# A change to a kernel

A Trainium2 kernel in raw Bass. Each change is traced through the code before it is run; then its result is given, and at the end why.

## The inputs

From the reference program:

~~~python
D_MODEL = 1024
BATCH = 1
SEQ = 512
DEPTH = 2
F32 = jnp.float32
N_BRANCH = 4
ROPE_THETA = 500000.0
NORM_EPS = 1e-6
Q_BLOCK = 128
NEG_INF = -1e30
GDN_HEADS = 4
GDN_DK = 64
GDN_DV = 64
GDN_CONV = 4
GDN_CHUNK = 64
MLA_HEADS = 4
MLA_Q_LORA = 256
MLA_KV_LORA = 128
MLA_NOPE = 64
MLA_ROPE = 32
MLA_DV = 64
RWKV_HEADS = 4
RWKV_DH = 64
RWKV_DECAY_LORA = 64
RWKV_AAA_LORA = 64
RWKV_GATE_LORA = 128
RWKV_GN_EPS = 64e-5
DSA_HEADS = 4
DSA_DH = 64
IDX_HEADS = 8
IDX_DH = 64
IDX_TOPK_MAX = 256
D_FF = 4 * D_MODEL
GDN_QKV = 2 * GDN_HEADS * GDN_DK + GDN_HEADS * GDN_DV
GDN_SPLITS = (GDN_QKV, GDN_HEADS, GDN_HEADS, GDN_HEADS * GDN_DV)
MLA_SPLITS = (MLA_Q_LORA, MLA_KV_LORA, MLA_ROPE)
RWKV_W = RWKV_HEADS * RWKV_DH
RWKV_SPLITS = (RWKV_W, RWKV_W, RWKV_W, RWKV_DECAY_LORA, RWKV_AAA_LORA, RWKV_GATE_LORA)
DSA_W = DSA_HEADS * DSA_DH
DSA_SPLITS = (IDX_HEADS * IDX_DH, IDX_DH, IDX_HEADS, DSA_W, DSA_W, DSA_W)
GATE_SPLITS = (D_MODEL,) * N_BRANCH
~~~

The reference program's inputs, by name, type and shape:

~~~text
x: float32 [1, 512, 1024]
positions: int32 [1, 512]
mix_norm_g: float32 [2, 1024]
w_in: float32 [2, 1024, 7920]
gdn_conv_w: float32 [2, 4, 768]
gdn_a_log: float32 [2, 4]
gdn_dt_bias: float32 [2, 4]
gdn_norm_g: float32 [2, 64]
mla_q_norm_g: float32 [2, 256]
mla_kv_norm_g: float32 [2, 128]
mla_w_uq: float32 [2, 256, 384]
mla_w_ukv: float32 [2, 128, 512]
rwkv_mu: float32 [2, 1024]
rwkv_w0: float32 [2, 256]
rwkv_w_w2: float32 [2, 64, 256]
rwkv_a0: float32 [2, 256]
rwkv_w_a2: float32 [2, 64, 256]
rwkv_w_g2: float32 [2, 128, 256]
rwkv_k_k: float32 [2, 256]
rwkv_k_a: float32 [2, 256]
rwkv_r_k: float32 [2, 4, 64]
rwkv_ln_w: float32 [2, 256]
rwkv_ln_b: float32 [2, 256]
w_out_gdn: float32 [2, 256, 1024]
w_out_mla: float32 [2, 256, 1024]
w_out_rwkv: float32 [2, 256, 1024]
w_out_dsa: float32 [2, 256, 1024]
w_o: float32 [2, 1024, 1024]
mlp_norm_g: float32 [2, 1024]
w_up: float32 [2, 1024, 4096]
w_down: float32 [2, 4096, 1024]
final_norm_g: float32 [1024]
~~~

## The kernel

This version passes the check below. Parts that the changes do not touch are left out, as marked.

~~~python
from contextlib import ExitStack
from itertools import chain
import numpy as np
import concourse.bass as bass
from concourse import mybir
ALU = mybir.AluOpType
ACT = mybir.ActivationFunctionType
F32 = mybir.dt.float32
F32R = mybir.dt.float32r
I32 = mybir.dt.int32
AX_X = mybir.AxisListType.X
P = 128
T = 512
D = 1024
L = 2
KT = D // P
TT = T // P
C = 64
NC = T // C
H = 4
M = TT * H
# ... lines 22 to 30 left out
LEVELS = (8, 16, 32)
BLOCK = 8
# ... lines 33 to 62 left out
def _constants():
# ... lines 64 to 73 left out
    half = lambda a: np.asarray(a, np.float32)[np.arange(P) % C, :C]
# ... lines 75 to 113 left out
    at, cols = 0, []
# ... lines 115 to 119 left out
    return np.ascontiguousarray(np.concatenate(cols, axis=1))
# ... lines 121 to 130 left out
def build(nc, x_in, pos_in, wstream, par_in, const_in, tabs, x_dram, out):
    ctx = ExitStack()
    with ctx:
# ... lines 134 to 158 left out
        with nc.sbuf_tensor("arena", [P, AQ * T], F32) as arena:
            pass
        parts = sb("parts", [P, 4, KT, T], F32R)
        def ar(q, shape, at=0):
            n = int(np.prod(shape))
            v = arena[:, q * T + at:q * T + at + n]
            if len(shape) == 1:
                return v
            names = " ".join("abcd"[:len(shape)])
            return v.rearrange(f"p ({names}) -> p {names}", **{k: s for k, s in zip("abcd", shape)})
        xT = ar(AQ - KT, (KT, T))
        def cst(name):
            a, w = CONST[name]
            return consts[:, a:a + w]
# ... lines 173 to 178 left out
        S, per, before, key = {}, {}, {}, {}
# ... lines 180 to 189 left out
        a_full = sem("a_full")
        f_full = sem("f_full")
        v_full = sem("v_full")
# ... lines 193 to 208 left out
        for name, n in (
            ("split_hi", NU), ("split_lo", NU),
            ("n_sq", 16), ("n_acc", 14), ("n_var", 2), ("n_rec", 1), ("n_rs", 1), ("n_g", 8), ("n_hi", 16), ("n_h", 16),
# ... lines 212 to 218 stand in the diff
            ("g_l2s", 1), ("g_qk", 1), ("g_t1", 1), ("g_sp", 1), ("g_t2", 1), ("g_g", 2), ("g_feat", 6), ("g_gc", 1),
            ("g_row", 2), ("g_d", 2), ("g_prep", 1),
# ... lines 221 to 233 left out
        def at(l, name, k):
            return l * per[key[name]] + before[name] + k
# ... lines 236 to 241 left out
            def next(self, pool, done, value=None):
                i = self.used[pool] % len(self.pools[pool])
                self.used[pool] += 1
                sem_, emptied = self.reader[pool][i]
                if value is None:
                    self.counts[key[done]] = self.counts.get(key[done], 0) + 1
                    value = self.counts[key[done]]
                self.reader[pool][i] = (S[done], value)
                return self.pools[pool][i], sem_, emptied
# ... lines 251 to 253 left out
            def next(self):
                self.n += 1
                return self.n
            def bank(self):
                return self.banks[(self.n - 1) % len(self.banks)]
        def compact(V, i):
            n = M * BLOCK
            return V["y"].rearrange("p m c -> p (m c)")[:, i * n:(i + 1) * n].rearrange("p (m c) -> p m c", c=BLOCK)
        def of_parity(view, hp):
            return view.rearrange("p (k x) c -> p k x c", x=2)[:, :, hp, :]
        def quarter(i):
            return slice(i * C, (i + 1) * C)
# ... lines 266 to 268 left out
        R = dict(
            rw=ar(0, (4, T + 1)), rm=ar(9, (8, T)), sw=ar(5, (2, T)), cs=ar(7, (2, T)), a=ar(35, (2, T)), g=ar(29, (2, T)),
            p=ar(17, (2, T)), pi=ar(19, (2, T)), pe=ar(21, (2, T)), kk=ar(23, (2, T)), tmp=ar(25, (2, T)),
            rt=ar(27, (2, T)), et=ar(0, (2, T)), bd=ar(31, (2, T)), kd=ar(33, (2, T)),
            bh=ar(39, (2, T)), kh=ar(41, (2, T)), bon=ar(43, (2, T)),
            e_tok=ar(17, (TT, 256)), b_tok=ar(19, (TT, 256)), k_tok=ar(21, (TT, 256)), v_tokz=ar(23, (TT, 2, 256)),
            u=ar(9, (M, C)), ark=ar(5, (M, C)), arb=ar(7, (M, C)), akk=ar(11, (M, C)),
            x=ar(35, (M, C)), y=ar(37, (M, C)), t=ar(15, (M, C)),
            wt=ar(13, (2, T)), y1=ar(15, (TT, 256)), up=ar(17, (TT, 256)), o=ar(9, (2, T)), sq=ar(11, (2, T)),
        )
        G = dict(
            g_of=gsm[:, 4, :].unsqueeze(2).to_broadcast([P, M, C]),
            ci=mg[:, 0:6, :], zi=mg[:, 4:6, :], co=ar(31, (6, T)), z=ar(13, (2, T)), sig=ar(37, (6, T)), sq=ar(0, (4, T)), rs=ar(37, (4, T)),
            egc=ar(15, (2, T)), ers=ar(17, (2, T)), beta=ar(19, (2, T)), kb=ar(0, (2, T)), rt=ar(2, (2, T)), et=ar(4, (2, T)),
            bh=ar(21, (2, T)), vb=ar(23, (2, T)), d=ar(7, (M, C)), u=ar(37, (M, C)), arb=ar(39, (M, C)),
            e_tok=ar(15, (TT, 256)), v_tok=ar(19, (TT, 256)), b_tok=ar(17, (TT, 256)),
            x=ar(25, (M, C)), y=ar(27, (M, C)), t=ar(29, (M, C)),
            wt=ar(0, (2, T)), up=ar(4, (TT, 256)), o=ar(7, (2, T)), sq2=ar(9, (2, T)),
            g_wide=ar(41, (M * C,)), b_wide=ar(43, (M * C,)),
# ... lines 288 to 314 left out
        def _(sp):
            sp.dma_start(consts[:, 0:2 * P], const_in[:, 0:2 * P]).then_inc(const_here, 16)
            for half in range(2):
                cols = slice(half * D // 2, (half + 1) * D // 2)
                sp.dma_start(xin[:, :, cols], x_in.rearrange("(t p) d -> p t d", p=P)[:, :, cols]).then_inc(x_here[half], 16)
# ... lines 320 to 348 left out
        def _(pool):
            pool.dma_start(par[:], par_in[0]).then_inc(par_here, 16)
            for g in range(L * NU):
                l, u = divmod(g, NU)
                pool.wait_ge(S["split_hi"], g + 1)
                for half in range(2):
                    ks = slice(4 * half, 4 * half + 4)
                    raw = ring[:, g % RING, ks, :]
                    ins = nc.gpsimd.tensor_tensor(w_lo[:, g % SPLIT, ks, :], raw, w_hi[:, g % SPLIT, ks, :].bitcast(F32), ALU.subtract)
# ... lines 358 to 374 left out
        def _(pe):
# ... lines 376 to 384 left out
            def split_product(g, b, hi, lo, sem_name=None, k0=0, between=None):
                s = g % SPLIT
                for k in range(KT):
                    if sem_name:
# ... lines 389 to 396 stand in the diff
                return ins
            def feat_group(want, l, hi, lo, pool, done, sem_name=None, k0=0):
# ... lines 399 to 402 left out
            def mean_square(l):
# ... lines 404 to 406 left out
                mm(b[:], cst("ones"), sums[1], start=True, stop=True).then_inc(v_full, 1)
# ... lines 408 to 421 left out
            def gate(l, br, m, between=None):
                g = begin_unit(("merge", br, m), l)
                b, reader, emptied = banks.next("a", "mg_sig")
                pe.wait_ge(reader, emptied)
                split_product(g, b, h_hi, h_lo, between=between).then_inc(a_full, 1)
                return merges_to(g)
            def gates(l, br, i):
                return [gate(l, br, 2 * i), gate(l, br, 2 * i + 1)]
            def merge(l, br, slot, i, output=None):
                numbers = gates(l, br, i)
# ... lines 432 to 490 left out
            def pair_matrices(lhs, rhs, x):
                b0, reader, emptied = banks.next("v", x + "_mat")
                pe.wait_ge(reader, emptied)
                b1, reader, emptied = banks.next("v", x + "_mat")
                pe.wait_ge(reader, emptied)
                for k in range(TT * 2):
                    t, f = divmod(k, 2)
                    for p_ in range(2):
                        cols = quarter(2 * t + p_)
                        last0 = mm(b0[quarter(p_), k * C:(k + 1) * C], lhs[0:C, f, cols], rhs[0:C, f, cols], start=True, stop=True)
                        last1 = mm(b1[quarter(p_), k * C:(k + 1) * C], lhs[C:P, f, cols], rhs[C:P, f, cols], start=True, stop=True)
                last0.then_inc(v_full, 1)
                last1.then_inc(v_full, 1)
            def chunk_products(pool, done, half, lhs, rhs):
                b, reader, emptied = banks.next(pool, done)
                pe.wait_ge(reader, emptied)
                for k in range(M // 2):
                    m = half * M // 2 + k
                    for p_ in range(2):
                        ins = mm(b[quarter(p_), k * C:(k + 1) * C], lhs[quarter(p_), m, :], rhs(m, p_), start=True, stop=True)
                ins.then_inc(v_full if pool == "v" else a_full, 1)
            def spread_rows(l, x, V):
                b, reader, emptied = banks.next("v", x + "_e")
                pe.wait_ge(reader, emptied)
                pe.wait_ge(S[x + "_uc"], at(l, x + "_uc", 1))
                uc, at_ = compact(V, 0), 0
                for k in range(BLOCK - 1):
                    n = M * (BLOCK - 1 - k)
# ... lines 519 to 560 stand in the diff
                for c in range(NC):
                    t, par_ = divmod(c, 2)
                    rows = slice(par_ * C, (par_ + 1) * C)
                    if c:
                        pe.wait_ge(S[x + "_s"], at(l, x + "_s", c))
                    b0, reader, emptied = banks.next("v", x + "_ws")
                    pe.wait_ge(reader, emptied)
                    b1, reader, emptied = banks.next("v", x + "_ws")
                    pe.wait_ge(reader, emptied)
                    for f in range(2):
                        last0 = mm(b0[rows, quarter(f)], V["wt"][0:C, f, c * C:(c + 1) * C], state[0:C, f, :], start=True, stop=True)
                        last1 = mm(b1[rows, quarter(f)], V["wt"][C:P, f, c * C:(c + 1) * C], state[C:P, f, :], start=True, stop=True)
                    last0.then_inc(v_full, 1)
                    last1.then_inc(v_full, 1)
# ... lines 575 to 580 left out
                    cols = [slice(h * C, (h + 1) * C) for h in range(H)]
# ... lines 582 to 607 left out
            def block_sums(l, need, k, src, tiles, done, pool="v"):
                pe.wait_ge(S[need], at(l, need, k))
                for i in range(tiles):
                    b, reader, emptied = banks.next(pool, done)
                    pe.wait_ge(reader, emptied)
                    mm(b[:], cst("blocks"), src[:, i, :], start=True, stop=True).then_inc(a_full if pool == "a" else v_full, 1)
            def attention(l, x, scores, fill):
                V = Dv if x == "d" else Mv
                steps = [(qt, h) for qt in range(TT) for h in range(H)]
                for i in range(len(steps) + 3):
                    if i < len(steps) and i % 2 == 0:
                        qt, h = steps[i]
                        n = (qt + 1) * P
                        b0, reader, emptied = banks.next("v", x + "_ss")
                        pe.wait_ge(reader, emptied)
                        b1, reader, emptied = banks.next("v", x + "_ss")
                        pe.wait_ge(reader, emptied)
                        last0, last1 = scores(b0[:, 0:n], b1[:, 0:n], h // 2, slice(qt * P, n), slice(0, n))
                        last0.then_inc(v_full, 1)
                        last1.then_inc(v_full, 1)
# ... lines 628 to 656 left out
            for l in range(L):
# ... lines 658 to 705 left out
                for t in range(TT):
                    ins = nc.tensor.transpose(b[:, t * P:(t + 1) * P], misc[:, 1, t * P:(t + 1) * P], cst("ident"))
# ... lines 708 to 712 left out
                pe.wait_ge(S["r_feat"], at(l, "r_feat", 4))
                pair_matrices(R["bd"], R["et"], "r")
# ... lines 715 to 728 stand in the diff
                block_sums(l, "r_o", NC, R["o"], 2, "r_mean")
                numbers.append(gate(l, 2, 1))
                block_sums(l, "r_sq2", 1, R["sq"], 2, "r_gv", "a")
                more = [gate(l, 2, 2)]
                block_sums(l, "g_sq", 1, G["sq"], 4, "g_l2", "a")
                more.append(gate(l, 2, 3))
                pe.wait_ge(S["r_out"], at(l, "r_out", 1))
                merge_outputs(0, numbers)
# ... lines 737 to 749 left out
                mm(b[:, 0:M], cst("upto"), gsm[:, 4, :], start=True, stop=True).then_inc(v_full, 1)
                for half in range(2):
                    chunk_products("v", "g_row", half, G["g_of"], lambda m, p_: cst("upto")[quarter(p_), quarter(p_)])
                merge(l, 2, 0, 2)
                numbers = [gate(l, 2, 6)]
                pe.wait_ge(S["g_prep"], at(l, "g_prep", 1))
                pair_matrices(G["co"][:, 2:4, :], G["kb"], "g")
# ... lines 757 to 765 stand in the diff
                scan(l, "g", G, lambda: next(pieces))
                index_steps = iter([(qt, f) for qt in range(1, TT) for f in range(4)])
                def index_pair():
                    qt, f = next(index_steps)
                    n = (qt + 1) * P
                    b0, reader, emptied = banks.next("a", "d_sc")
                    pe.wait_ge(reader, emptied)
                    b1, reader, emptied = banks.next("a", "d_sc")
                    pe.wait_ge(reader, emptied)
                    mm(b0[:, 0:n], Dv["iq"][0:C, f, qt * P:n], Dv["ik"][0:C, 0:n], start=True, stop=True).then_inc(a_full, 1)
                    mm(b1[:, 0:n], Dv["iq"][C:P, f, qt * P:n], Dv["ik"][C:P, 0:n], start=True, stop=True).then_inc(a_full, 1)
                for i in range(2, 10):
# ... lines 778 to 780 left out
                    if i == 3:
                        for nm in ("dup", "dup_rot"):
                            b, reader, emptied = banks.next("v", "d_ik")
                            pe.wait_ge(reader, emptied)
                            mm(b[:], cst(nm), misc[:, 1, :], start=True, stop=True).then_inc(v_full, 1)
                    for j in () if i == 2 else (0, 1) if i == 3 else (i - 2,):
# ... lines 787 to 790 left out
                        mm(b[:], cst("rot_d"), src, start=True, stop=True).then_inc(v_full, 1)
# ... lines 792 to 804 left out
                def indexed_merge(i):
                    numbers = []
# ... lines 807 to 823 left out
                mm(b[:], cst("ones"), Mv["sq"][:, 2, :], start=True, stop=True).then_inc(a_full, 1)
# ... lines 825 to 832 left out
                for nm in ("rep_m", "rep_rot"):
                    b, reader, emptied = banks.next("v", "m_krb")
                    pe.wait_ge(reader, emptied)
                    mm(b[:], cst(nm)[64:96, :], misc[64:96, 1, :], start=True, stop=True).then_inc(v_full, 1)
# ... lines 837 to 843 left out
                mm(b[:], cst("rot_q"), Mv["q"][:, 2, :], start=True, stop=True).then_inc(v_full, 1)
# ... lines 845 to 856 left out
                numbers = []
# ... lines 858 to 873 left out
                numbers = []
# ... lines 875 to 910 left out
        def _(act):
            act_fn = nc.scalar.activation
            filled = Filled(bank_a)
# ... lines 914 to 926 stand in the diff
                        act.wait_ge(a_full, filled.next())
                        b = filled.bank()
                        if nm == "v_tokz":
                            for p in range(2):
                                rows = slice(p * C, (p + 1) * C)
                                last = act_fn(V[nm][rows, 2 * half:2 * half + 2, p, :],
                                              b[rows, :].rearrange("p (t n) -> p t n", n=256), ACT.Copy)
                        else:
# ... lines 935 to 949 stand in the diff
                    b = filled.bank()
                    act_fn(V["o"][:, :, c * C:(c + 1) * C], b[:, 0:P].rearrange("p (f n) -> p f n", n=C), ACT.Copy).then_inc(S[x + "_o"], 1)
                    fill(c)
# ... lines 953 to 963 left out
            def piecewise_sig(l, i):
                if i in GATE_STEPS and GATE_STEPS.index(i) % 6 == 5:
# ... lines 966 to 969 left out
                    act_fn(sg[:, n % GATES, :], filled_f.bank()[:], ACT.Copy).then_inc(S["mg_raw"], 1)
# ... lines 971 to 978 left out
            def split_next():
                g = units[0]
                if g < L * NU:
                    act.wait_ge(w_here[g % RING], 16 * (g // RING + 1))
                    act_fn(w_hi[:, g % SPLIT, :, :], ring[:, g % RING, :, :],
                           ACT.Copy).then_inc(S["split_hi"], 1)
# ... lines 985 to 989 left out
            def take_tokens(m):
                act.wait_ge(a_full, filled.next())
                b = filled.bank()
                act_fn(xout[:, :, m * P:(m + 1) * P], b[:].rearrange("p (t n) -> p t n", n=P), ACT.Copy).then_inc(S["o_tok"], 1)
            def norm_root(l, parts=True):
                act.wait_ge(S["n_rec"], at(l, "n_rec", 1))
                act_fn(root, root, ACT.Sqrt).then_inc(S["n_rs"], 1)
                if parts:
                    for k in range(KT):
                        act.wait_ge(S["n_g"], at(l, "n_g", k + 1))
                        act_fn(h_hi[:, k, :], mg[:, k, :], ACT.Copy).then_inc(S["n_hi"], 1)
            def attention(l, x, V, slot, fill):
                steps = [(qt, h) for qt in range(TT) for h in range(H)]
                for i in range(len(steps) + 3):
# ... lines 1004 to 1009 left out
                    if 2 <= i < len(steps) + 2:
# ... lines 1011 to 1014 left out
                        act_fn(V["pt"][:, j % 4, 0:qt + 1, :], b[:, 0:(qt + 1) * P].rearrange("p (k n) -> p k n", n=P), ACT.Copy).then_inc(S[x + "_pt"], 1)
                    if i >= 4 and i % 2 == 0:
# ... lines 1017 to 1019 left out
                        act_fn(yo[:, slot, h // 2, qt * P:(qt + 1) * P], b[:, 0:P], ACT.Copy).then_inc(S[x + "_y"], 1)
                    fill(i)
            def inverse_roots(dst, scales, eps, sums, roots):
                for i, scale in enumerate(scales):
                    act.wait_ge(a_full, filled.next())
                    b = filled.bank()
                    act_fn(dst[:, i, :], b[:], ACT.Ln, scale=scale, bias=cst(eps)).then_inc(S[sums], 1)
                act.wait_ge(S[sums], sums_done(sums, len(scales)))
                act_fn(dst, dst, ACT.Exp, scale=-0.5).then_inc(S[roots], 1)
# ... lines 1029 to 1039 left out
            for l in range(L):
                norm_root(l)
                if l == 0:
                    for i in range(2):
                        act.wait_ge(S["tab_arg"], i + 1)
                        act_fn(POS["sin"][:, i, :], POS["red"][:, i, :], ACT.Sin)
                        act_fn(POS["cos"][:, i, :], POS["red"][:, i, :], ACT.Sin, scale=0.5).then_inc(S["tab_sin"], 1)
                def take_rw(i):
# ... lines 1048 to 1051 left out
                    act_fn(R["rw"][:, i % 4, 1:T + 1], b[:], ACT.Copy).then_inc(S["r_in"], 1)
                    split_next()
                def take_low_rank(name, bias):
                    for f in range(2):
# ... lines 1056 to 1059 left out
                        else:
                            act_fn(R[name][:, f, :], b[:], ACT.Copy).then_inc(S["r_lora"], 1)
# ... lines 1062 to 1079 left out
                act_fn(R["p"], R["cs"], ACT.Exp, scale=-DECAY).then_inc(S["r_dec"], 1)
                act_fn(R["pi"], R["cs"], ACT.Exp, scale=DECAY).then_inc(S["r_dec"], 1)
                act.wait_ge(S["r_ex"], at(l, "r_ex", 1))
                act_fn(R["pe"], R["sw"], ACT.Exp, scale=-DECAY).then_inc(S["r_dec"], 1)
                take_rw(7)
                for i in range(2):
                    act.wait_ge(a_full, filled.next())
                    b = filled.bank()
                    act_fn(misc[:, i, :], b[:], ACT.Copy).then_inc(S["misc_in"], 1)
# ... lines 1089 to 1091 left out
                act_fn(ab[:, :, :], b[:].rearrange("p (t n) -> p t n", n=P)[:, :, 96:112], ACT.Copy).then_inc(S["ab_in"], 1)
                for i in range(6):
                    act.wait_ge(a_full, filled.next())
                    b = filled.bank()
                    act_fn(G["ci"][:, i, :], b[:], ACT.Copy).then_inc(S["g_in"], 1)
                    split_next()
                    if i == 3:
                        act_fn(gsm[:, 5, :], ab[:, :, 4:8], ACT.Sigmoid)
                        act.wait_ge(S["g_t1"], at(l, "g_t1", 1))
                        act_fn(gsm[:, 1, :], gsm[:, 1, :], ACT.Exp).then_inc(act_step, 1)
                        act_fn(sml[:, 8:12], pr("a_log"), ACT.Exp).then_inc(S["g_t2"], 1)
                        act.wait_ge(act_step, l + 1)
# ... lines 1104 to 1111 stand in the diff
                        act.wait_ge(f_full, filled_f.next())
                        act.wait_ge(S["g_conv"], at(l, "g_conv", 5 if c == 3 else 6))
                        act_fn(G["zi"][:, c // 4, :], filled_f.bank()[:], ACT.Copy).then_inc(S["g_z"], 1)
# ... lines 1115 to 1126 left out
                for i in range(6):
# ... lines 1128 to 1131 left out
                    act_fn(dst, b[:], ACT.Exp if i < 4 else ACT.Copy).then_inc(S["g_feat"], 1)
                for half in range(2):
                    ms = slice(half * M // 2, (half + 1) * M // 2)
                    act.wait_ge(S["g_row"], at(l, "g_row", half + 1))
                    act_fn(G["d"][:, ms, :], G["d"][:, ms, :], ACT.Exp).then_inc(S["g_d"], 1)
                merge_sig(l)
                merge_sig(l, 1)
# ... lines 1139 to 1145 stand in the diff
                        act.wait_ge(f_full, filled_f.next())
                        act_fn(Dv["iq"][:, c // 4, :], filled_f.bank()[:], ACT.Copy).then_inc(S["d_in"], 1)
                        split_next()
# ... lines 1149 to 1159 left out
                for i in range(2, 10):
# ... lines 1161 to 1164 left out
                    if i < 8:
                        dst = Dv["iq"][:, i, :] if i < 4 else Dv["q"][:, i - 4, :] if i < 6 else Dv["k"][:, i - 6, :]
                        act_fn(dst, b[:], ACT.Copy).then_inc(S["d_in"], 1)
                    else:
                        act_fn(Dv["vf"][:, i - 8, :], b[:], ACT.Copy).then_inc(S["d_vf"], 1)
# ... lines 1170 to 1172 left out
                for half in range(2):
                    act.wait_ge(a_full, filled.next())
                    b = filled.bank()
                    act_fn(Dv["v"][:, 2 * half:2 * half + 2, :], b[:].rearrange("p (t n) -> p t n", n=256), ACT.Copy).then_inc(S["d_v"], 1)
# ... lines 1177 to 1181 left out
                for j in range(2):
                    act.wait_ge(a_full, filled.next())
                    b = filled.bank()
                    act_fn(Mv["cq"][:, j, :], b[:], ACT.Copy).then_inc(S["m_in"], 1)
# ... lines 1186 to 1190 left out
                for i in range(3):
                    act.wait_ge(a_full, filled.next())
                    b = filled.bank()
                    act_fn(Mv["q"][:, i, :], b[:], ACT.Copy).then_inc(S["m_q"], 1)
                act.wait_ge(S["d_acc"], at(l, "d_acc", 24))
                for f in range(2):
                    act.wait_ge(a_full, filled.next())
                    b = filled.bank()
                    act_fn(Mv["k"][:, f, :], b[:], ACT.Copy).then_inc(S["m_k"], 1)
                for half in range(2):
                    act.wait_ge(a_full, filled.next())
                    b = filled.bank()
                    act_fn(Mv["v"][:, 2 * half:2 * half + 2, :], b[:].rearrange("p (t n) -> p t n", n=256), ACT.Copy).then_inc(S["m_v"], 1)
# ... lines 1204 to 1213 left out
                for i in range(4):
                    if i > 1:
                        merge_sig(l)
                    for m in range(mg_tile, mg_tile + 2):
                        act.wait_ge(S["mg_done"], at(l, "mg_done", 24 + m + 1))
                        act_fn(mg_hi[:, m, :], mg[:, m, :], ACT.Copy).then_inc(S["mg_hi"], 1)
                    mg_tile += 2
                act.wait_ge(x_back, 16 * (l + 1))
                for m in range(8):
                    act.wait_ge(S["wo_done"], at(l, "wo_done", m + 1))
                    act_fn(h_hi[:, m, :], xT[:, m, :], ACT.Copy, scale=pr("mlp_g", m)).then_inc(S["n_hi"], 1)
# ... lines 1225 to 1250 left out
            for t in (2, 3):
                act_fn(xout[:, t, :], xout[:, t, :], ACT.Copy, scale=root[:, t:t + 1]).then_inc(o_out_act, 1)
        @block.vector
        def _(dve):
# ... lines 1255 to 1261 left out
            def link(ins):
                ins.then_inc(dve_step, 1)
                dve.wait_ge(dve_step, reached("step"))
            def tt(out_, a, b, op):
                link(v.tensor_tensor(out_, a, b, op))
# ... lines 1267 to 1270 left out
            MUL, ADD, SUB = ALU.mult, ALU.add, ALU.subtract
# ... lines 1272 to 1286 left out
            def norm(l, gain):
# ... lines 1288 to 1292 left out
                for k in range(KT):
                    dve.wait_ge(S["n_hi"], at(l, "n_hi", k + 1))
                    v.tensor_tensor(h_lo[:, k, :], mg[:, k, :], h_hi[:, k, :].bitcast(F32), SUB).then_inc(S["n_h"], 1)
            def low_part(l, k):
                dve.wait_ge(S["n_hi"], at(l, "n_hi", KT + k + 1))
                v.scalar_tensor_tensor(h_lo[:, k, :], xT[:, k, :], pr("mlp_g", k), h_hi[:, k, :].bitcast(F32), MUL, SUB).then_inc(S["n_h"], 1)
# ... lines 1299 to 1304 left out
            def bank3(b, n):
                return b[:].rearrange("p (m n) -> p m n", n=n)
            def wide(mask):
                return cst(mask).unsqueeze(1).to_broadcast([P, M // 2, C])
            def masked(x, dst, mask):
                for hp in range(2):
                    dve.wait_ge(v_full, filled.next())
                    b = filled.bank()
                    v.tensor_tensor(of_parity(dst, hp), bank3(b, C), mask(hp), MUL).then_inc(S[x + "_mat"], 1)
                    dve.wait_ge(S[x + "_mat"], reached(x + "_mat"))
            def block_columns(x, V):
                tt(V["x"], V["u"], cst("blocks_c").unsqueeze(1).to_broadcast([P, M, C]), MUL)
                v.tensor_reduce(compact(V, 0), V["x"].rearrange("p m (b j) -> p m j b", j=BLOCK), AX_X, ADD).then_inc(S[x + "_uc"], 1)
            def block_inverses(x, V):
                xc = compact(V, 1)
                link(v.tensor_copy(xc, cst("eye_b").unsqueeze(1).to_broadcast([P, M, BLOCK])))
                dve.wait_ge(v_full, filled.next())
                b, at_ = filled.bank(), 0
                for k in range(BLOCK - 1):
                    n = BLOCK - 1 - k
                    product = compact(V, 2)[:, :, 0:n]
                    ins = v.tensor_tensor(product, b[:, at_:at_ + M * n].rearrange("p (m c) -> p m c", c=n),
                                          xc[:, :, k:k + 1].to_broadcast([P, M, n]), MUL)
                    if k == BLOCK - 2:
                        ins.then_inc(S[x + "_e"], 1)
# ... lines 1330 to 1360 stand in the diff
                dve.wait_ge(S[x + "_u"], at(l, x + "_u", 2))
                for c in range(NC):
                    t, par_ = divmod(c, 2)
                    rows = slice(par_ * C, (par_ + 1) * C)
                    for hp in range(2):
                        dve.wait_ge(v_full, filled.next())
                        b = filled.bank()
                        heads = lambda a_: a_.rearrange("p (f x n) -> p f x n", f=2, x=2)[:, :, hp, :]
                        v.tensor_tensor(heads(un_z[rows, par_, :]), heads(V["up"][rows, t, :]),
                                        b[rows, 0:P].rearrange("p (f n) -> p f n", f=2), SUB).then_inc(S[x + "_ws"], 1)
# ... lines 1371 to 1373 left out
                    for f in range(2):
                        ins = v.scalar_tensor_tensor(out=state[:, f, :], in0=state[:, f, :], scalar=pc[:, f, c:c + 1],
# ... lines 1376 to 1432 left out
            for l in range(L):
# ... lines 1434 to 1480 left out
                v.tensor_tensor(R["sw"], R["cs"], R["sw"], SUB).then_inc(S["r_ex"], 1)
# ... lines 1482 to 1537 left out
                    for _ in range(2 if c == 0 else 1 if c < 7 else 0):
                        next(late_steps)
                dve.wait_ge(S["g_sp"], at(l, "g_sp", 1))
# ... lines 1541 to 1557 stand in the diff
                    b = filled.bank()
                    v.scalar_tensor_tensor(R["o"][:, f, :], b[:], -1.0 / C, R["o"][:, f, :], MUL, ADD).then_inc(S["r_mean"], 1)
                    dve.wait_ge(S["r_mean"], reached("r_mean"))
                v.tensor_tensor(R["sq"], R["o"], R["o"], MUL).then_inc(S["r_sq2"], 1)
                dve.wait_ge(S["r_sq2"], reached("r_sq2"))
                dve.wait_ge(S["g_sig"], at(l, "g_sig", 6))
                tt(G["co"][:, 0:2, :], mg[:, 6:8, :], G["sig"][:, 0:2, :], MUL)
                tt(G["co"][:, 2:6, :], mg[:, 0:4, :], G["sig"][:, 2:6, :], MUL)
                v.tensor_tensor(G["sq"], G["co"][:, 0:4, :], G["co"][:, 0:4, :], MUL).then_inc(S["g_sq"], 1)
# ... lines 1567 to 1586 left out
                for half in range(2):
                    ms = slice(half * M // 2, (half + 1) * M // 2)
# ... lines 1589 to 1591 left out
                    v.tensor_tensor(G["d"][:, ms, :], G["d"][:, ms, :], wide("shut_c"), ADD).then_inc(S["g_row"], 1)
# ... lines 1593 to 1598 left out
                link(v.tensor_copy(pc[:], G["egc"].rearrange("p f (c k) -> p f c k", k=C)[:, :, :, C - 1]))
                tt(G["kb"], k_, G["beta"], MUL)
                tt(G["rt"], q_, G["egc"], MUL)
                tt(G["et"], G["kb"], G["egc"], MUL)
                tt(G["bh"], k_, G["ers"], MUL)
                v.tensor_tensor(G["vb"], v_, G["beta"], MUL).then_inc(S["g_prep"], 1)
                dve.wait_ge(S["g_prep"], reached("g_prep"))
                merge(l, True)
                dve.wait_ge(S["g_d"], at(l, "g_d", 2))
                masked("g", G["u"], lambda hp: of_parity(G["d"], hp))
# ... lines 1609 to 1617 stand in the diff
                dve.wait_ge(S["g_sq2"], reached("g_sq2"))
                dve.wait_ge(S["g_gs"], at(l, "g_gs", 1))
# ... lines 1620 to 1699 left out
                v.tensor_tensor(Mv["sq"][:, 2, :], misc[:, 0, :], misc[:, 0, :], MUL).then_inc(S["m_sq"], 1)
# ... lines 1701 to 1717 left out
                v.tensor_copy(Mv["bias"][:, 3 * P:T], cst("causal")).then_inc(S["m_bias"], 1)
# ... lines 1719 to 1838 left out
        at, n = PAR[name]
# ... lines 1840 to 1880 left out
~~~

## The check

Each version is built for the chip and then run in the instruction-level simulator with its race detector on. The run must end, and the outputs must be finite and agree with the reference within bounds. A version can fail by a data race, a semaphore race, a deadlock, NaN or inf, wrong values, a read of memory that it has not written, or a refusal by the build. The simulator fills memory that was never written with NaN and refuses most reads of bytes that still belong to an earlier tile.

## Change 1, to the kernel above

~~~diff
--- before.py
+++ after.py
@@ -212,7 +212,7 @@
             ("x_t", 0), ("o_tok", 0), ("o_out", 0), ("tab", 0), ("tab_sin", 0), ("tab_arg", 0),
             ("r_in", 8), ("r_zero", 1), ("r_mix", 8), ("r_act", 2), ("r_lora", 6), ("r_cum", 1), ("r_dec", 3),
             ("r_ex", 1), ("r_sq", 1), ("r_l2", 2), ("r_l2s", 1), ("r_bsq", 2), ("r_bon", 2), ("r_feat", 4),
-            ("r_tok", 8), ("r_mat", 8), ("r_uc", 1), ("r_e", 1), ("r_x1", 2), ("r_ti", 2), ("r_y", 6), ("r_t", 4), ("r_x", 6),
+            ("r_tok", 8), ("r_mat", 8), ("r_uc", 1), ("r_e", 1), ("r_sol", 1), ("r_x1", 2), ("r_ti", 2), ("r_y", 6), ("r_t", 4), ("r_x", 6),
             ("r_wt", 2), ("r_y1", 2), ("r_u", 2), ("r_ws", 2 * NC), ("r_s", NC), ("r_o", NC),
             ("r_mean", 2), ("r_sq2", 1), ("r_gv", 2), ("r_gs", 1), ("r_out", 1),
             ("g_in", 6), ("g_z", 2), ("g_conv", 6), ("g_sig", 6), ("g_sq", 1), ("g_l2", 4),
@@ -389,8 +389,8 @@
                         pe.wait_ge(S[sem_name], k0 + k + 1)
                     mm(b[:], w_hi[:, s, k, :], hi[:, k, :], start=k == 0, stop=False)
                     mm(b[:], w_hi[:, s, k, :], lo[:, k, :], start=False, stop=False)
-                if between:
-                    between()
+                    if between and k + 1 == between[0]:
+                        between[1]()
                 pe.wait_ge(S["split_lo"], g + 1)
                 for k in range(KT):
                     ins = mm(b[:], w_lo[:, s, k, :], hi[:, k, :], start=False, stop=k == KT - 1)
@@ -519,42 +519,50 @@
                     ins = mm(b[:, at_:at_ + n], cst(f"row{k}"), uc[:, :, k + 1:BLOCK], start=True, stop=True)
                     at_ += n
                 ins.then_inc(v_full, 1)
-            def invert(l, x, V, fill):
+            def invert(l, x, V, before_last=None):
                 for half in range(2):
                     pe.wait_ge(S[x + "_x1"], at(l, x + "_x1", half + 1))
                     chunk_products("a", x + "_ti", half, V["x"], lambda m, p_: cst("ident")[quarter(p_), quarter(p_)])
                 for n in range(len(LEVELS)):
+                    last = n == len(LEVELS) - 1
                     for half in range(2):
                         if n:
                             pe.wait_ge(S[x + "_t"], at(l, x + "_t", 2 * (n - 1) + half + 1))
                         else:
                             pe.wait_ge(S[x + "_ti"], at(l, x + "_ti", half + 1))
                         chunk_products("v", x + "_y", half, V["u"], lambda m, p_: V["t"][quarter(p_), m, :])
+                    if last and before_last:
+                        before_last()
                     for half in range(2):
                         pe.wait_ge(S[x + "_y"], at(l, x + "_y", 2 * n + half + 1))
                         if n:
                             pe.wait_ge(S[x + "_x"], at(l, x + "_x", 2 * (n - 1) + half + 1))
-                        if n < len(LEVELS) - 1:
-                            chunk_products("v", x + "_t", half, V["x"], lambda m, p_: V["y"][quarter(p_), m, :])
-                    for half in range(2):
+                        chunk_products("v", x + "_x" if last else x + "_t", half, V["y"] if last else V["x"],
+                                       lambda m, p_: V["x" if last else "y"][quarter(p_), m, :])
+                    for half in range(0 if last else 2):
                         chunk_products("v", x + "_x", half, V["y"], lambda m, p_: V["x"][quarter(p_), m, :])
-                    fill(n)
             def through(l, x, V, rhs):
-                pe.wait_ge(S[x + "_x"], at(l, x + "_x", 2 * len(LEVELS)))
-                b0, reader, emptied = banks.next("a", x + "_wt")
-                pe.wait_ge(reader, emptied)
-                b1, reader, emptied = banks.next("a", x + "_wt")
-                pe.wait_ge(reader, emptied)
-                for k in range(2 * TT):
-                    f, t = divmod(k, TT)
-                    for hp in range(2):
-                        h = 2 * f + hp
-                        last0 = mm(b0[quarter(hp), k * C:(k + 1) * C], V["e_tok"][0:C, t, quarter(h)], V["x"][0:C, t * H + h, :], start=True, stop=True)
-                        last1 = mm(b1[quarter(hp), k * C:(k + 1) * C], V["e_tok"][C:P, t, quarter(h)], V["x"][C:P, t * H + h, :], start=True, stop=True)
+                wt = None
+                for half in range(2):
+                    pe.wait_ge(S[x + "_x"], at(l, x + "_x", 2 * (len(LEVELS) - 1) + half + 1))
+                    if x == "r":
+                        pe.wait_ge(S["r_y1"], at(l, "r_y1", half + 1))
+                    if half == 0:
+                        chunk_products("a", x + "_u", 0, V["x"], lambda m, p_: rhs[quarter(p_), m // H, quarter(m % H)])
+                        b0, reader, emptied = banks.next("a", x + "_wt")
+                        pe.wait_ge(reader, emptied)
+                        b1, reader, emptied = banks.next("a", x + "_wt")
+                        pe.wait_ge(reader, emptied)
+                    for f in range(2):
+                        for t in (2 * half, 2 * half + 1):
+                            k = f * TT + t
+                            for hp in range(2):
+                                h = 2 * f + hp
+                                last0 = mm(b0[quarter(hp), k * C:(k + 1) * C], V["e_tok"][0:C, t, quarter(h)], V["x"][0:C, t * H + h, :], start=True, stop=True)
+                                last1 = mm(b1[quarter(hp), k * C:(k + 1) * C], V["e_tok"][C:P, t, quarter(h)], V["x"][C:P, t * H + h, :], start=True, stop=True)
                 last0.then_inc(a_full, 1)
                 last1.then_inc(a_full, 1)
-                for half in range(2):
-                    chunk_products("a", x + "_u", half, V["x"], lambda m, p_: rhs[quarter(p_), m // H, quarter(m % H)])
+                chunk_products("a", x + "_u", 1, V["x"], lambda m, p_: rhs[quarter(p_), m // H, quarter(m % H)])
             def scan(l, x, V, fill):
                 pe.wait_ge(S[x + "_s0"], at(l, x + "_s0", 1))
                 pe.wait_ge(S[x + "_wt"], at(l, x + "_wt", 2))
@@ -715,14 +723,14 @@
                 transposes((R["et"],), "r")
                 pair_matrices(R["kd"], R["et"], "r")
                 transposes((R["rm"][:, 4:6, :], R["bh"], R["kh"]), "r")
-                numbers = [gate(l, 2, 0, lambda: spread_rows(l, "r", R))]
+                numbers = [gate(l, 2, 0, (4, lambda: spread_rows(l, "r", R)))]
                 pair_matrices(R["kd"], R["rt"], "r")
                 pair_matrices(R["bd"], R["rt"], "r")
-                invert(l, "r", R, lambda n: None)
-                pe.wait_ge(S["r_tok"], at(l, "r_tok", 8))
-                for half in range(2):
-                    chunk_products("v", "r_y1", half, R["akk"], lambda m, p_: R["v_tokz"][quarter(p_), m // H, p_, quarter(m % H)])
-                pe.wait_ge(S["r_y1"], at(l, "r_y1", 2))
+                def akk_values():
+                    pe.wait_ge(S["r_tok"], at(l, "r_tok", 8))
+                    for half in range(2):
+                        chunk_products("v", "r_y1", half, R["akk"], lambda m, p_: R["v_tokz"][quarter(p_), m // H, p_, quarter(m % H)])
+                invert(l, "r", R, akk_values)
                 through(l, "r", R, R["y1"])
                 pieces = unit_pieces(l, [("gd", 6), ("gd", 7)], "g_z")
                 scan(l, "r", R, lambda: next(pieces))
@@ -757,9 +765,9 @@
                 transposes((G["et"],), "g")
                 pair_matrices(G["co"][:, 2:4, :], G["co"][:, 0:2, :], "g")
                 transposes((G["vb"], G["bh"]), "g")
-                numbers.append(gate(l, 2, 7, lambda: spread_rows(l, "g", G)))
+                numbers.append(gate(l, 2, 7, (8, lambda: spread_rows(l, "g", G))))
                 merge_outputs(0, numbers)
-                invert(l, "g", G, lambda n: None)
+                invert(l, "g", G)
                 pe.wait_ge(S["g_tok"], at(l, "g_tok", 6))
                 through(l, "g", G, G["v_tok"])
                 pieces = unit_pieces(l, [("ds", 0), ("ds", 1)], "d_in")
@@ -914,13 +922,17 @@
             filled_f = Filled(bank_f)
             def bank_m(b):
                 return b[:].rearrange("p (m n) -> p m n", n=C)
-            def invert(l, x, V, fill):
+            def spread_blocks(l, x, V):
+                act.wait_ge(S[x + "_sol"], at(l, x + "_sol", 1))
+                for j in range(C // BLOCK):
+                    cols = slice(j * BLOCK, (j + 1) * BLOCK)
+                    ins = act_fn(V["x"][:, :, cols], compact(V, 1), ACT.Copy, scale=cst("blocks_c")[:, j * BLOCK:j * BLOCK + 1])
+                ins.then_inc(S[x + "_x1"], 2)
+            def invert(l, x, V):
                 for half in range(2):
                     act.wait_ge(a_full, filled.next())
                     b = filled.bank()
                     act_fn(V["t"][:, half * M // 2:(half + 1) * M // 2, :], bank_m(b), ACT.Copy).then_inc(S[x + "_ti"], 1)
-                for n in range(len(LEVELS)):
-                    fill(n)
             def tok(l, x, V, names):
                 for nm in names:
                     for half in range(2):
@@ -935,15 +947,17 @@
                             last = act_fn(V[nm][:, 2 * half:2 * half + 2, :], b[:].rearrange("p (t n) -> p t n", n=256), ACT.Copy)
                         last.then_inc(S[x + "_tok"], 1)
             def after_inverse(l, x, V):
+                wt = V["wt"].rearrange("p f (t x c) -> p (f t) x c", x=2, c=C)
+                def take_u(half):
+                    act.wait_ge(a_full, filled.next())
+                    b = filled.bank()
+                    act_fn(V["up"][:, 2 * half:2 * half + 2, :], b[:].rearrange("p (t n) -> p t n", n=256), ACT.Copy).then_inc(S[x + "_u"], 1)
+                take_u(0)
                 for p_ in range(2):
                     act.wait_ge(a_full, filled.next())
                     b = filled.bank()
-                    wt = V["wt"].rearrange("p f (t x c) -> p (f t) x c", x=2, c=C)
                     act_fn(wt[:, :, p_, :], bank_m(b), ACT.Copy).then_inc(S[x + "_wt"], 1)
-                for half in range(2):
-                    act.wait_ge(a_full, filled.next())
-                    b = filled.bank()
-                    act_fn(V["up"][:, 2 * half:2 * half + 2, :], b[:].rearrange("p (t n) -> p t n", n=256), ACT.Copy).then_inc(S[x + "_u"], 1)
+                take_u(1)
             def outputs(l, x, V, fill):
                 for c in range(NC):
                     act.wait_ge(a_full, filled.next())
@@ -1104,8 +1118,9 @@
                         act_fn(gsm[:, 1, :], gsm[:, 1, :], ACT.Ln, bias=1.0).then_inc(S["g_sp"], 1)
                 act.wait_ge(S["r_feat"], at(l, "r_feat", 4))
                 tok(l, "r", R, ("e_tok", "v_tokz", "b_tok", "k_tok"))
+                spread_blocks(l, "r", R)
                 merge_sig(l, 1)
-                invert(l, "r", R, lambda n: None)
+                invert(l, "r", R)
                 after_inverse(l, "r", R)
                 def conv_sigmoid(c):
                     if c in (3, 7):
@@ -1139,7 +1154,7 @@
                 act.wait_ge(S["g_prep"], at(l, "g_prep", 1))
                 tok(l, "g", G, ("e_tok", "v_tok", "b_tok"))
                 merge_sig(l, 1)
-                invert(l, "g", G, lambda n: None)
+                invert(l, "g", G)
                 after_inverse(l, "g", G)
                 def take_first(c):
                     if c in (3, 7):
@@ -1330,31 +1345,38 @@
                         dve.wait_ge(S[x + "_e"], reached(x + "_e"))
                     else:
                         link(ins)
-                    tt(xc[:, :, k + 1:BLOCK], xc[:, :, k + 1:BLOCK], product, SUB)
+                    ins = v.tensor_tensor(xc[:, :, k + 1:BLOCK], xc[:, :, k + 1:BLOCK], product, SUB)
+                    if k == BLOCK - 2 and x + "_sol" in S:
+                        ins.then_inc(S[x + "_sol"], 1)
+                    else:
+                        link(ins)
                     at_ += M * n
+            def block_diagonal(x, V):
+                xc = compact(V, 1)
                 for half in range(2):
                     ms = slice(half * M // 2, (half + 1) * M // 2)
                     shape = [P, M // 2, C // BLOCK, BLOCK]
                     v.tensor_tensor(V["x"][:, ms, :].rearrange("p m (b j) -> p m b j", j=BLOCK), xc[:, ms, :].unsqueeze(2).to_broadcast(shape),
                                     cst("blocks_c").rearrange("p (b j) -> p b j", j=BLOCK).unsqueeze(1).to_broadcast(shape), MUL).then_inc(S[x + "_x1"], 1)
                     dve.wait_ge(S[x + "_x1"], reached(x + "_x1"))
-            def invert(l, x, V, fill):
+            def invert(l, x, V, before_last=None):
                 halves = [slice(half * M // 2, (half + 1) * M // 2) for half in range(2)]
                 for n, s in enumerate(LEVELS):
+                    last = n == len(LEVELS) - 1
                     for ms in halves:
                         dve.wait_ge(v_full, filled.next())
                         b = filled.bank()
                         v.tensor_tensor(V["y"][:, ms, :], bank3(b, C), wide(f"level{s}_c"), MUL).then_inc(S[x + "_y"], 1)
-                    if n < len(LEVELS) - 1:
-                        for ms in halves:
-                            dve.wait_ge(v_full, filled.next())
-                            b = filled.bank()
-                            v.tensor_tensor(V["t"][:, ms, :], V["t"][:, ms, :], bank3(b, C), SUB).then_inc(S[x + "_t"], 1)
+                    if last and before_last:
+                        before_last()
+                    for ms in () if last else halves:
+                        dve.wait_ge(v_full, filled.next())
+                        b = filled.bank()
+                        v.tensor_tensor(V["t"][:, ms, :], V["t"][:, ms, :], bank3(b, C), SUB).then_inc(S[x + "_t"], 1)
                     for ms in halves:
                         dve.wait_ge(v_full, filled.next())
                         b = filled.bank()
                         v.tensor_tensor(V["x"][:, ms, :], V["x"][:, ms, :], bank3(b, C), SUB).then_inc(S[x + "_x"], 1)
-                    fill(n)
             def scan(l, x, V, fill):
                 v.memset(state[:], 0.0).then_inc(S[x + "_s0"], 1)
                 dve.wait_ge(S[x + "_s0"], reached(x + "_s0"))
@@ -1541,17 +1563,17 @@
                 stt(gsm[:, 2, :], gsm[:, 0, :], 0.0, gsm[:, 1, :], ALU.max, ADD)
                 stt(th(4), th(2), -1.0, sml[:, 8:12].unsqueeze(1).to_broadcast([P, TT, H]), MUL, MUL)
                 masked("r", R["u"], lambda hp: wide("before_c"))
-                dve.wait_ge(S["r_tok"], at(l, "r_tok", 8))
                 block_columns("r", R)
                 masked("r", R["akk"], lambda hp: wide("before_c"))
                 block_inverses("r", R)
                 masked("r", R["ark"], lambda hp: wide("upto_c"))
                 masked("r", R["arb"], lambda hp: wide("upto_c"))
-                invert(l, "r", R, lambda n: None)
-                for half in range(2):
-                    dve.wait_ge(v_full, filled.next())
-                    b = filled.bank()
-                    v.tensor_scalar(R["y1"][:, 2 * half:2 * half + 2, :], b[:].rearrange("p (t n) -> p t n", n=256), -1.0, None, MUL).then_inc(S["r_y1"], 1)
+                def negate_akk_values():
+                    for half in range(2):
+                        dve.wait_ge(v_full, filled.next())
+                        b = filled.bank()
+                        v.tensor_scalar(R["y1"][:, 2 * half:2 * half + 2, :], b[:].rearrange("p (t n) -> p t n", n=256), -1.0, None, MUL).then_inc(S["r_y1"], 1)
+                invert(l, "r", R, negate_akk_values)
                 scan(l, "r", R, late_conv)
                 for f in range(2):
                     dve.wait_ge(v_full, filled.next())
@@ -1609,9 +1631,10 @@
                 block_columns("g", G)
                 masked("g", G["arb"], lambda hp: of_parity(G["d"], hp))
                 block_inverses("g", G)
+                block_diagonal("g", G)
                 merge(l, True)
                 dve.wait_ge(S["g_tok"], at(l, "g_tok", 6))
-                invert(l, "g", G, lambda n: None)
+                invert(l, "g", G)
                 scan(l, "g", G, lambda c: None)
                 dve.wait_ge(S["g_o"], at(l, "g_o", NC))
                 v.tensor_tensor(G["sq2"], G["o"], G["o"], MUL).then_inc(S["g_sq2"], 1)
~~~

### Trace

1. The hunks, in order:
   - Counter table: adds `("r_sol", 1)`.
   - `split_product`: `between` becomes a pair, called inside the hi loop after product k+1.
   - PE `invert`: drops `fill`, adds `before_last`, and merges the last level's x products into the t loop.
   - PE `through`: now issues u half 0, both wt banks half by half, then u half 1. The r_y1 waits move inside.
   - PE r and g calls: pairs (4, ...) and (8, ...); the akk products become `akk_values`, passed into `invert`.
   - ACT: new `spread_blocks`, which writes V["x"], reads compact(V, 1) and adds 2 to x1. `after_inverse` now takes u0, wt, wt, u1.
   - ACT calls: `spread_blocks` goes after `tok` for r.
   - DVE: the last update of `block_inverses` increments r_sol; `block_diagonal` is split out; `invert` gains `before_last`.
   - DVE r: the r_tok wait is dropped and `negate_akk_values` moves into `invert`. DVE g: `block_diagonal("g", G)` is called.

2. Does the gate with a pair still pass one spread? KT = 8. With between[0] = 4, the call runs once, after k = 3; with 8, after k = 7, which is the old place. The gate's open group sits in `b` from pool a, and `spread_rows` takes a pool v bank, so its start=True is in another bank. Its r_uc wait is met by DVE `block_columns`, which needs only the u mask; the u matrices were issued before the gate. No cycle through this gate shows.

3. Does r_sol close? For x = "r" and k = 6 the DVE increments r_sol by 1; ACT waits `at(l, "r_sol", 1)`. The key is absent for g, so `link(ins)` runs there. ACT blocks before `merge_sig`, but the spread that DVE needs comes in the hi part of the gate, ahead of the `split_lo` wait. The spread therefore does not wait for ACT to take that gate's output.

4. `spread_blocks` writes R["x"] (columns 35T to 37T) in eight strips: x[:, :, 8j:8j+8] = xc * blocks_c[:, 8j]. The old form multiplied by a mask constant within each 8-column block, so the scale column has the same meaning. The earlier reader of x on DVE, `tensor_reduce`, precedes r_sol: its r_uc increment is what releases the PE spread that `block_inverses` consumes. The increment of 2 on the last strip meets PE waits 1 and 2; ScalarE is strict FIFO. The scale is a [P,1] SBUF operand, which is a legal form. compact(V, 1) lies in R["y"] and is next overwritten after the level 0 y products, which follow r_ti, itself issued on ACT after these reads.

5. The dropped DVE r_tok wait: what did it cover? Next written are R["x"] (35T), compact areas in y (37T) and akk (11T, the old rm[2:4]). The printed transposes read et (0T), rm[4:6] (13T), bh (39T) and kh (41T). None overlap those writes. ACT's tok outputs span 17T to 27T. ACT still runs `tok` before `spread_blocks`, and PE waits r_tok 8 in `akk_values`.

6. The last level, n = 2. PE order in pool v: y0, y1, akk0, akk1, x0, x1. DVE order: y, y, then `negate_akk_values` twice, then x, x. The fills match. y1 = ar(15) aliases t = ar(15). The last readers of t are the two y products of n = 2; DVE has consumed both v_full fills before it writes y1, and no t update follows at the last level. PE's x0 waits r_y 5 and r_x 3; x1 waits 6 and 4. lhs V["y"] and rhs V["x"] are as in the old last x product. DVE updates x half 0 while PE may read half 1 only, which is different m. The aliasing is closed by the second y fill.

7. `through` for r, first trip, half = 0. Waits: r_x 5 and r_y1 1. It issues `chunk_products("a", x + "_u", 0, ...)`, eight m by two quarters of matmuls, whose last one does `ins.then_inc(... a_full, 1)`. Only then come the wt matmuls reading `V["e_tok"][0:C, t, quarter(h)]` for t = 0, 1. For half = 1 the wt matmuls read e_tok t = 2, 3, then the two wt increments, then u1. On ACT, `take_u(0)` comes first: it waits a_full for the u0 fill and writes `V["up"][:, 0:2, :]`.

8. Can that write meet the e_tok reads? The dictionary R has `e_tok=ar(17, (TT, 256))` and `up=ar(17, (TT, 256))`. Both are 4 * 256 = 1024 floats per partition, starting at 17T = column 8704. So up[:, 0:2, :] is columns 8704 to 9215, exactly e_tok[:, 0:2, :], on all 128 partitions. PE's wt reads for t = 0, 1 are issued after the u0 increment. ACT's only wait is that u0 fill. The r_wt increments come after `take_u(0)`, and PE does not wait on ACT between u0 and the t = 0, 1 reads except for bank reuse by earlier readers, whose order the printed `banks.next` ties to older consumers.

9. Could a bank wait accidentally order it? If a wt bank were u0's own bank, PE would wait r_u 1, the end of the ACT write. The reads would then be ordered but find u values in place of e_tok, so wt would be wrong. With other banks, the pair is unordered. The pool a size is left out, but three or more banks give the race: u0, b0 and b1 are then distinct. In the old order both wt banks were complete before u, because matmuls complete in program order, so the ACT write to up came after the last e_tok read. That guard is gone.

10. Does g share it? G has e_tok at 15T and up at 4T (4T to 6T); wt is at 0T. et at 4T was transposed earlier, and tok consumed those fills. For g the new order of reads and writes is free of that overlap.

11. ACT and PE orders in pool a match (u0, wt0, wt1, u1), and `scan` waits r_wt 2, so no hang arises. The first fault met is in layer 0: ACT writing R["up"][:, 0:2, :] over R["e_tok"][:, 0:2, :] while PE's wt matmuls still have to read it, with nothing ordering the two. On some timing the values would also go wrong, but the detector should report the unordered pair first. The forecast is a data race.

Verdict before the run: it fails with a data race (chance of passing: 4 in 100).

### Result

The version failed with a data race.

~~~text
RaceCondition: Single-core race (core 0)
WRITE(arena) without proper synchronization with prior op READ(arena) which is PE instruction #962, but this WRITE is only synchronized with PE instructions through #961.
Prior Instruction I-2701 :  PE Matmult wait:S[r_ti]>=2 out=[dt.float32@bank_a1_set:[[512, 64], [1, 64]]] in=[dt.float32@arena_set+17920:[[23040, 64], [1, 64]], dt.float32@arena_set+8704:[[23040, 64], [1, 64]]] start_tensor_calc=True stop_tensor_calc=True tile_size=(64, 64) tile_position=(0, 0) 
Current Instruction I-13770 : ACT Activation wait:S[a_full]>=37 out=[dt.float32@arena_set+8704:[[23040, 128], [1, 512]]] in=[dt.float32@bank_a0_set:[[512, 128], [1, 512]], 0, 1, 0] func=ActivationFunctionType.Copy  update:S[r_u]++1
~~~

## Trying a fix

Steps 7 to 9 found it: ACT, synchronized through PE #961, writes up from bank_a0 at 8704 while PE #962 reads e_tok there for bank_a1. A repair needs disjoint storage; akk's area at 11T is finished with, and moving up there keeps the early u half.

~~~diff
--- before.py
+++ after.py
@@ -275,5 +275,5 @@
             u=ar(9, (M, C)), ark=ar(5, (M, C)), arb=ar(7, (M, C)), akk=ar(11, (M, C)),
             x=ar(35, (M, C)), y=ar(37, (M, C)), t=ar(15, (M, C)),
-            wt=ar(13, (2, T)), y1=ar(15, (TT, 256)), up=ar(17, (TT, 256)), o=ar(9, (2, T)), sq=ar(11, (2, T)),
+            wt=ar(13, (2, T)), y1=ar(15, (TT, 256)), up=ar(11, (TT, 256)), o=ar(9, (2, T)), sq=ar(11, (2, T)),
         )
         G = dict(
~~~

The akk products precede u half 0 in PE order, so its a_full increment covers their reads of 11T to 13T. R["sq"] reuses that area only after DVE's scan has read up. No other printed view is live there. A use in left-out lines, or a later fault that the first race hid, remains possible; a pass is likelier. Chance of passing: 87 in 100.

The patched version passed the check.

The pass confirms that moving `up` to 11T closes the race and that nothing hidden behind it fails the check; the patched version was not run on a chip. The patch cures the fault: the two views no longer share bytes, and the early u half stays. It adds no wait and gives up no part of the change. The try's "A repair needs disjoint storage" is too strong: issuing u half 0 after the wt products, as before the change, would also order the write, but would give up the early u half.

## Why change 1 failed

The rule comes from the code: a write over aliased bytes must be ordered after the last read of the old contents, and when another engine does that read, a wait must give the order. Before the change both wt fills preceded the u fills, so ACT's wait for the first u fill also covered every read of e_tok.

A chip would be exposed too: the Trainium skill's page "Trainium Architecture — The Big Picture" says engines run in parallel and that unsynchronised access to the same memory is a real hazard. The failing version was not run on a chip, so wrong wt values there were not seen.

The trace in hindsight. The forecast of a data race was right, and steps 7 and 8 decided it. Step 9 left the pool size open, since those lines are left out. The message settles the case: the first wt product uses another bank than u0, and its wait is on r_ti, not r_u, so no bank wait ordered the pair by accident.

Step 4's claim about the mask columns rested on the unprinted `blocks_c`; the patched version keeps that code and passes. Step 10's clearing of g agrees with the patched version, whose G layout is unchanged.

To carry over. When a change moves a product and its copy-out ahead of other products, look up the copy's destination in the buffer map and check that no later-issued product still reads an aliased operand. A semaphore on the first product covers only reads up to that product.
